# A change to a kernel

A Trainium2 kernel in raw Bass. Each change is traced through the code before it is run; then its result is given, and at the end why.

## The inputs

From the reference program:

~~~python
D_MODEL = 1024
BATCH = 1
SEQ = 1024
DEPTH = 1
ATT_HEADS = 4
ATT_QK_DIM = D_MODEL // 16
ATT_V_DIM = 2 * ATT_QK_DIM
ATT_WIDTH = ATT_HEADS * ATT_V_DIM
Q_COLS = ATT_HEADS * 2 * ATT_QK_DIM
Q_BLOCK = 128
LRU_WIDTH = D_MODEL // 4
LRU_BLOCKS = 4
LRU_BLOCK_DIM = LRU_WIDTH // LRU_BLOCKS
LRU_CONV = 4
LRU_C = 8.0
CONV_WIDTH = D_MODEL // 4
CONV_KERNEL = 31
COL_WIDTHS = (Q_COLS, Q_COLS, ATT_WIDTH, LRU_WIDTH, LRU_WIDTH, CONV_WIDTH, CONV_WIDTH)
IN_COLS = sum(COL_WIDTHS)
SPLIT_POINTS = tuple(sum(COL_WIDTHS[:i + 1]) for i in range(len(COL_WIDTHS) - 1))
V_START = 2 * Q_COLS
V_END = V_START + ATT_WIDTH
D_MIX = ATT_WIDTH + LRU_WIDTH + CONV_WIDTH
N_EXPERTS = 32
TOP_K = 4
D_EXPERT = D_MODEL
SWIGLU_LIMIT = 7.0
SWIGLU_ALPHA = 1.702
MOE_BLOCK = 128
LN_EPS = 1e-5
kernel_name = "hymba_style_diffattn_rglru_conformer_moe_deepnorm"
~~~

The reference program's inputs, by name, type and shape:

~~~text
x: float32 [1, 1024, 1024]
ln_in_g: float32 [1024]
ln_in_b: float32 [1024]
w_in: float32 [1, 1024, 2560]
lam_q1: float32 [1, 64]
lam_k1: float32 [1, 64]
lam_q2: float32 [1, 64]
lam_k2: float32 [1, 64]
subln_g: float32 [1, 128]
lru_conv_w: float32 [1, 4, 256]
lru_conv_b: float32 [1, 256]
lru_wa: float32 [1, 4, 64, 64]
lru_ba: float32 [1, 256]
lru_wx: float32 [1, 4, 64, 64]
lru_bx: float32 [1, 256]
lru_lambda: float32 [1, 256]
cf_conv_w: float32 [1, 31, 256]
cf_conv_b: float32 [1, 256]
cf_ln_g: float32 [1, 256]
cf_ln_b: float32 [1, 256]
w_out: float32 [1, 1024, 1024]
ln1_g: float32 [1, 1024]
ln1_b: float32 [1, 1024]
router_w: float32 [1, 1024, 32]
router_b: float32 [1, 32]
moe_w1: float32 [1, 32, 1024, 2048]
moe_b1: float32 [1, 32, 2048]
moe_w2: float32 [1, 32, 1024, 1024]
moe_b2: float32 [1, 32, 1024]
ln2_g: float32 [1, 1024]
ln2_b: float32 [1, 1024]
~~~

## The kernel

This version passes the check below. Parts that the changes do not touch are left out, as marked.

~~~python
import math
from contextlib import ExitStack
import concourse.bass as bass
from concourse import mybir
F32 = mybir.dt.float32
F32R = mybir.dt.float32r
F16 = mybir.dt.float16
BF16 = mybir.dt.bfloat16
I32 = mybir.dt.int32
U32 = mybir.dt.uint32
ALU = mybir.AluOpType
ACT = mybir.ActivationFunctionType
AX = mybir.AxisListType
P = 128
D = 1024
S = 1024
KT = D // P
TT = S // P
HALF = 512
EPS = 1e-5
ALPHA = 2.0 ** 0.25
HEADS = 4
DK = D // 16
DV = 2 * DK
# ... lines 25 to 29 left out
CT = GROUP // P
LRU_TAPS, CF_TAPS = 4, 31
LRU_C = 8.0
EXPERTS = 32
TOP_K = 4
LIMIT = 7.0
SWIGLU_ALPHA = 1.702
CAP = 256
PIECE = 256
HK = KT // 2
PIECES = 12
RAW = 3
SPLIT = 4
MAX_BLOCKS = (S * TOP_K + EXPERTS * CAP) // CAP
TABLE = MAX_BLOCKS + 1
TILES = (1, 2)
BIG = 1 << 20
IN_PIECES = ["cf_a", "cf_b", "lru_x", "lru_y", "v0", "v1", "q0", "q1", "k0", "k1"]
IN_COLUMN = {"q0": 0, "q1": 256, "k0": 512, "k1": 768, "v0": 1024, "v1": 1280,
             "lru_x": 1536, "lru_y": 1792, "cf_a": 2048, "cf_b": 2304}
FRONT_SLOTS = 4
ROW_LRU_W, ROW_LRU_B, ROW_BA, ROW_BX, ROW_LAMBDA = 0, 4, 5, 6, 7
ROW_CF_W, ROW_CF_B, ROW_CF_G, ROW_CF_BETA, CHAN_ROWS = 8, 39, 40, 41, 42
def evacuation_jobs():
    jobs = [("chan", "act"), ("dpar", "act")]
# ... lines 55 to 75 left out
    for t in range(TT + 1):
        if t < TT:
            jobs += [(("mix", t, c), "dve") for c in range(2)]
# ... lines 79 to 86 stand in the diff
                 cf_conv_w, cf_conv_b, cf_ln_g, cf_ln_b, w_out, ln1_g, ln1_b,
                 router_w, router_b, moe_w1, moe_b1, moe_w2, moe_b2, ln2_g, ln2_b, out):
    JOBS = evacuation_jobs()
# ... lines 90 to 92 left out
        for n, name in enumerate(name for name, by in JOBS if by == engine):
            ORDINAL[name] = n
    READER = dict(JOBS)
# ... lines 96 to 101 stand in the diff
    h1_tiles = h1_rows.rearrange("(t p) d -> p t d", p=P)
    w_in_v = w_in[0].rearrange("(k p) n -> p k n", p=P)
    w_out_v = w_out[0].rearrange("(k p) n -> p k n", p=P)
# ... lines 105 to 107 left out
    with ctx:
# ... lines 109 to 113 left out
        def sem(name):
            return ctx.enter_context(nc.semaphore(name))
        ring = sb("ring", [P, PIECES, KT * PIECE])
        h_res = sb("h_res", [P, TT, D])
        big = sb("big", [P, KT, S])
        scr = sb("scr", [P, 4, S])
        cfb = sb("cfb", [P, CT, S])
        lrx = sb("lrx", [P, CT, S])
        def slot(s):
# ... lines 123 to 128 stand in the diff
        qT = ring[:, 6:8, :].rearrange("p s (h t) -> p (s h) t", h=2)
        kT = ring[:, 8:10, :].rearrange("p s (h t) -> p (s h) t", h=2)
        v = ring[:, 10:12, :].rearrange("p s (t n) -> p (s t) n", n=HALF)
# ... lines 132 to 138 left out
        xc, ga, gx, mul = (scr[:, i, :] for i in range(4))
        alibi = scr[:, 2, :]
        h1T = big[:, 4, :].rearrange("p (k q) -> p k q", k=KT)
# ... lines 142 to 151 stand in the diff
            return nc.alloc_sbuf_tensor_at(name, shape, F32R, offset=at[base_name] + first * row)
        high = alias("high", ring, "ring", 4, [P, SPLIT, HK, HALF])
# ... lines 154 to 162 stand in the diff
        sig = scr[:, 1, :].rearrange("p (t n) -> p t n", t=2)
        lin = scr[:, 3, :].rearrange("p (t n) -> p t n", t=2)
        pick = scr[:, 2, :].bitcast(F16).rearrange("p (t s) -> p t s", t=TT)
        y_got = big[:, :, :].rearrange("p (b k) s -> p b k s", b=2)
        ident = sb("ident", [P, P])
# ... lines 168 to 170 left out
        before = sb("before", [P, P], BF16)
# ... lines 172 to 174 left out
        ones_r = sb("ones_r", [P, P], F32R)
# ... lines 176 to 200 left out
        gates = sb("gates", [P, TT, TOP_K])
        gsum = sb("gsum", [P, TT])
        rank_of = sb("rank_of", [P, EXPERTS, TT])
        rank_now = sb("rank_now", [P, TT])
        count = sb("count", [P, EXPERTS])
# ... lines 206 to 211 left out
        offset_f = sb("offset_f", [P, TABLE])
        left_f = sb("left_f", [P, TABLE])
        expert_i = sb("expert_i", [1, TABLE], I32)
# ... lines 215 to 218 left out
        first = sb("first", [P, EXPERTS])
# ... lines 220 to 223 left out
        iota_s = sb("iota_s", [P, CAP], F16)
        token_at = sb("token_at", [P, 2], I32)
        ps = ctx.enter_context(nc.psum_tensor("ps", [P, 8, HALF], F32))
        def bank(name):
            return ps[:, 4 + NUMBER[name] % 4, :]
        x_loaded = [sem(f"x_loaded{i}") for i in range(4)]
        params_loaded = sem("params_loaded")
        gate_w_loaded = sem("gate_w_loaded")
        gather_go = sem("gather_go")
# ... lines 233 to 239 stand in the diff
        act_step = sem("act_step")
        job_full = sem("job_full")
        read_by = {"act": sem("read_by_act"), "dve": sem("read_by_dve")}
# ... lines 243 to 274 left out
        h1_gain = sem("h1_gain")
        h1_ready = sem("h1_ready")
        h1_stored = sem("h1_stored")
# ... lines 278 to 284 stand in the diff
        slots_full = sem("slots_full")
        slots_ready = sem("slots_ready")
        x_got = sem("x_got")
        xT_full = sem("xT_full")
        xT_read = sem("xT_read")
        high_ready = sem("high_ready")
        low_by_dve = sem("low_by_dve")
        low_by_pool = sem("low_by_pool")
        xT_high_ready = sem("xT_high_ready")
# ... lines 294 to 301 left out
        y_read = sem("y_read")
        y_stored = sem("y_stored")
        rank_step = sem("rank_step")
# ... lines 305 to 311 stand in the diff
        fin_std = sem("fin_std")
        fin_norm = sem("fin_norm")
# ... lines 314 to 320 left out
            with eng.Else():
                body(TILES[1])
# ... lines 323 to 329 stand in the diff
            return g * (16 * PIECES // RAW) + 16 * (n // RAW + 1)
        def high_count(g, n):
            return g * PIECES + (n + 1)
        def wait_low(eng, g, n):
            if by_pool(n):
                eng.wait_ge(low_by_pool, g * (PIECES // RAW) + (n // RAW + 1))
            else:
                eng.wait_ge(low_by_dve, g * (2 * PIECES // RAW) + (2 * (n // RAW) + n % RAW + 1))
        def split_low(eng, ops, g, n):
            eng.wait_ge(high_ready, high_count(g, n))
            ops.tensor_tensor(low[:, n % SPLIT], raw[:, n % RAW], high[:, n % SPLIT].bitcast(F32),
                              ALU.subtract).then_inc(low_by_pool if by_pool(n) else low_by_dve, 1)
        block = ctx.enter_context(nc.Block())
        def full(eng, name):
            eng.wait_ge(job_full, NUMBER[name] + 1)
        def was_read(eng, name):
            eng.wait_ge(read_by[READER[name]], ORDINAL[name] + 1)
        @block.sync
        def _(sp):
            def w_in_piece(i):
# ... lines 350 to 353 left out
                sp.dma_start(slot(i % FRONT_SLOTS), w_in_v[:, :, c:c + PIECE]).then_inc(w_loaded[i % FRONT_SLOTS], 16)
            for i in range(4):
                sp.dma_start(x_in[:, 2 * i:2 * i + 2, :], x_tiles[:, 2 * i:2 * i + 2, :]).then_inc(x_loaded[i], 16)
            for i in range(len(IN_PIECES)):
                w_in_piece(i)
                if i == 1:
                    sp.dma_start(norm_rows[:, 0, :], ln_in_g.partition_broadcast(P)).then_inc(norm_loaded[0], 16)
                    sp.dma_start(norm_rows[:, 1, :], ln_in_b.partition_broadcast(P)).then_inc(norm_loaded[0], 16)
            for i in range(4):
                last = max(n for n in range(len(IN_PIECES)) if n % FRONT_SLOTS == i)
                full(sp, LAST_USE[IN_PIECES[last]])
                sp.dma_start(slot(i), w_out_v[:, :, i * PIECE:(i + 1) * PIECE]).then_inc(w_loaded[i], 16)
            full(sp, ("o",) + UNITS[-1])
# ... lines 367 to 373 stand in the diff
                    c, kh = (p // 2 % 2) * D + (p // 4) * HALF, p % 2
                    src = w1_v[e, :, HK * kh:HK * (kh + 1), c:c + HALF]
                else:
                    c, kh = (p % 2) * HALF, (p - 8) // 2
                    src = w2_v[e, :, HK * kh:HK * (kh + 1), c:c + HALF]
                if not isinstance(e, int):
                    src = src.rearrange("a p k n -> (a p) k n")
                sp.dma_start(raw[:, n % RAW], src).then_inc(raw_loaded[n % RAW], 16)
            for t in range(TT):
                sp.wait_ge(h1_ready, t + 1)
                sp.dma_start(h1_tiles[:, t, :], h_res[:, t, :]).then_inc(h1_stored, 16)
# ... lines 385 to 400 stand in the diff
            for t in range(TT):
                sp.wait_ge(out_ready, t + 1)
                sp.dma_start(out_tiles[:, t, :], h_res[:, t, :]).then_inc(out_stored, 16)
            sp.wait_ge(out_stored, 16 * TT)
            sp.wait_ge(h1_stored, 16 * TT)
        @block.gpsimd
        def _(pool):
            n = [0]
            def step(ins):
                n[0] += 1
                ins.then_inc(pool_step, 1)
                pool.wait_ge(pool_step, n[0])
# ... lines 413 to 416 left out
            for w, src in enumerate((lru_wa, lru_wx)):
                for i in range(CT):
                    for b in range(2):
                        pool.dma_start(gate_w[64 * b:64 * b + 64, w, i, 64 * b:64 * b + 64],
                                       src[0, 2 * i + b]).then_inc(gate_w_loaded, 16)
# ... lines 422 to 430 left out
            nc.gpsimd.iota(iota_s[:, :], pattern=[[1, CAP]], base=0, channel_multiplier=0,
                           allow_small_or_imprecise_dtypes=True)
# ... lines 433 to 439 stand in the diff
                step(nc.gpsimd.tensor_tensor(h_res[:, t, :], h_res[:, t, :], norm_rows[:, 0, :], ALU.mult))
                nc.gpsimd.tensor_tensor(h_res[:, t, :], h_res[:, t, :], norm_rows[:, 1, :],
# ... lines 442 to 452 left out
            def held():
                pool.sem_inc(gather_go, 1)
            def gather(g):
                for th in range(2):
                    pool.indirect_dma_start(
# ... lines 458 to 489 stand in the diff
                if t >= 2:
                    pool.wait_ge(summed, t - 1)
                for k in range(TOP_K):
# ... lines 493 to 497 left out
        def _(act):
            n = [0]
            def step(ins):
                n[0] += 1
                ins.then_inc(act_step, 1)
                act.wait_ge(act_step, n[0])
            loads = [
                (chan_rows[ROW_LRU_W:ROW_LRU_W + LRU_TAPS, :], lru_conv_w[0]), (chan_rows[ROW_LRU_B:ROW_LRU_B + 1, :], lru_conv_b),
                (chan_rows[ROW_BA:ROW_BA + 1, :], lru_ba), (chan_rows[ROW_BX:ROW_BX + 1, :], lru_bx),
                (chan_rows[ROW_LAMBDA:ROW_LAMBDA + 1, :], lru_lambda),
                (chan_rows[ROW_CF_W:ROW_CF_W + CF_TAPS, :], cf_conv_w[0]), (chan_rows[ROW_CF_B:ROW_CF_B + 1, :], cf_conv_b),
# ... lines 509 to 515 stand in the diff
            for dst, src in loads:
                act.dma_start(dst, src).then_inc(params_loaded, 16)
            def finish(ins, name):
                ins.then_inc(read_by["act"], 1)
# ... lines 520 to 542 left out
            nc.scalar.activation(soft[:, 3, :], soft[:, 2, :], ACT.Ln).then_inc(soft_s, 1)
            act.wait_ge(lam_s1, 1)
# ... lines 545 to 551 stand in the diff
                name = ("in", p, c, h)
                cols = slice(h * HALF, (h + 1) * HALF)
                full(act, name)
# ... lines 555 to 558 left out
                elif p == "lru_x":
                    finish(nc.scalar.copy(lrx[:, c, cols], bank(name)), name)
                elif p == "lru_y":
# ... lines 562 to 569 stand in the diff
                finish(nc.scalar.copy(v[:, t, :], bank(("v", t))), None)
            def gate_read(i):
                for w, dst, row in (("a", ga, ROW_BA), ("x", gx, ROW_BX)):
# ... lines 573 to 584 left out
                nc.scalar.activation(mul, mul, ACT.Sqrt).then_inc(root, 1)
# ... lines 586 to 595 left out
                    for h in range(2):
                        in_read(p, c, h)
# ... lines 598 to 603 stand in the diff
            for h in range(2):
                was_read(act, ("mean", h))
                nc.scalar.activation(cfa[:, :, h * HALF:(h + 1) * HALF], cfb[:, :, h * HALF:(h + 1) * HALF],
# ... lines 607 to 652 left out
            def h1T_read(t):
                for g in range(2):
                    full(act, ("h1T", t, g))
# ... lines 656 to 668 stand in the diff
                if n >= SPLIT:
                    act.wait_ge(piece_done, g * PIECES + (n - SPLIT + 1))
                nc.scalar.copy(high[:, n % SPLIT], raw[:, n % RAW]).then_inc(high_ready, 1)
            def xT_read_high(g, th):
                act.wait_ge(xT_full, g * 2 + (th + 1))
                nc.scalar.copy(xT_high[:, :, th * P:(th + 1) * P],
                               ps[:, 4 + 2 * th:6 + 2 * th, :].rearrange("p b (k n) -> p (b k) n", n=P))\
                    .then_inc(xT_high_ready, 1)
            for n in range(RAW):
# ... lines 678 to 691 stand in the diff
                left = act.value_load(left_i[0:1, bass.ds(g, 1)], min_val=-BIG, max_val=BIG)
                row = act.value_load(row_i[0:1, bass.ds(g, 1)], min_val=0, max_val=S * TOP_K)
                def body(tiles):
# ... lines 695 to 700 left out
                    def aT_read_high(c):
                        act.wait_ge(aT_full, g * 2 + (c + 1))
                        dst = act_high[:, HK * c:HK * (c + 1), 0:tiles * P].rearrange("p k (t n) -> p t k n", n=P)
                        src = ps[:, 4 + 2 * c:4 + 2 * c + tiles, :].rearrange("p t (k n) -> p t k n", n=P)
                        nc.scalar.copy(dst, src).then_inc(aT_high_ready, 1)
                    def y_take(c):
                        act.wait_ge(piece_done, g * PIECES + (11 + c))
                        nc.scalar.copy(y_out[:, 0:tiles, c * HALF:(c + 1) * HALF],
                                       ps[:, 2 * c:2 * c + tiles, :]).then_inc(y_read, 1)
# ... lines 710 to 730 left out
                    act.wait_ge(y_read, g * 2 + 4)
                    if tiles > 1:
                        act.dma_start(y_rows[bass.ds(row + P, P), :], y_out[:, 1, :]).then_inc(y_stored, 16)
                    else:
                        act.sem_inc(y_stored, 16)
                    act.dma_start(y_rows[bass.ds(row, P), :], y_out[:, 0, :]).then_inc(y_stored, 16)
# ... lines 737 to 744 left out
        def _(dve):
            V = nc.vector
            n = [0]
            def mark(ins):
                n[0] += 1
                ins.then_inc(dve_step, 1)
            def settle(behind=0):
                dve.wait_ge(dve_step, n[0] - behind)
            def step(ins):
                mark(ins)
                settle()
            def finish(ins):
                ins.then_inc(read_by["dve"], 1)
# ... lines 758 to 766 left out
            for hf in range(2):
                for t in range(4 * hf, 4 * hf + 4):
# ... lines 769 to 772 left out
                    else:
                        last.then_inc(mean_ready, 1)
# ... lines 775 to 777 left out
            dve.wait_ge(params_loaded, PARAM_LOADS)
# ... lines 779 to 829 left out
            V.engine_nop().then_inc(conv_out, 1)
# ... lines 831 to 837 left out
            def lru(i):
                dve.wait_ge(decays, i + 1)
                step(V.tensor_scalar(mul, mul, -1.0, 1.0, ALU.mult, ALU.add))
                V.tensor_scalar(mul, mul, 1e-30, None, ALU.max).then_inc(one_minus, 1)
# ... lines 842 to 860 left out
            V.tensor_tensor(cfb[:, 1, :], cfb[:, 1, :], cfa[:, 0, :], ALU.mult).then_inc(cf_scaled, 1)
# ... lines 862 to 911 left out
            def mix_read(t):
                for c in range(2):
                    full(dve, ("mix", t, c))
                    cols = slice(c * HALF, (c + 1) * HALF)
# ... lines 916 to 918 left out
                row_stats(h_res[:, t, :], t).then_inc(mix_mean, 1)
# ... lines 920 to 925 left out
                V.tensor_tensor(h_res[:, t, :], h_res[:, t, :], norm_rows[:, 1, :], ALU.add).then_inc(h1_ready, 1)
# ... lines 927 to 932 left out
            for t in range(TT):
                mix_read(t)
# ... lines 935 to 940 stand in the diff
            wide = [P, TT, EXPERTS]
            for k in range(TOP_K):
# ... lines 943 to 945 left out
            step(V.tensor_tensor(mask[:, :, :], one_hot[:, 0, :, :], one_hot[:, 1, :, :], ALU.add))
            step(V.tensor_tensor(mask[:, :, :], mask[:, :, :], one_hot[:, 2, :, :], ALU.add))
# ... lines 948 to 955 stand in the diff
            step(V.tensor_tensor_scan(ends[:, :], ones_t[:, 0:EXPERTS], blocks[:, :], 0.0, ALU.mult, ALU.add))
            mark(V.tensor_tensor(starts[:, :], ends[:, :], blocks[:, :], ALU.subtract))
# ... lines 958 to 964 left out
            step(V.tensor_tensor(cmp, iota_e[:, :].unsqueeze(1).broadcast_to(table),
                                 expert_f[:, :].unsqueeze(2).broadcast_to(table), ALU.is_equal))
            step(V.tensor_tensor(cmp, cmp, starts[:, :].unsqueeze(1).broadcast_to(table), ALU.mult))
# ... lines 968 to 973 stand in the diff
            step(V.tensor_reduce(left_f[:, :], cmp, AX.X, ALU.add))
            step(V.tensor_tensor(left_f[:, :], left_f[:, :], offset_f[:, :], ALU.add))
            mark(V.tensor_copy(left_i[:, :], left_f[0:1, :]))
            step(V.tensor_scalar(row_f[:, 0, :], left_f[:, :], float(CAP), None, ALU.min))
# ... lines 978 to 1035 stand in the diff
                after = dve.value_load(expert_i[0:1, bass.ds(g + 1, 1)], min_val=0, max_val=EXPERTS - 1)
                def body(tiles):
                    def clip(c, part):
                        dve.wait_ge(piece_done, g * PIECES + (4 * c + 2 * part + 2))
                        dst = (glu, lin)[part]
                        V.tensor_scalar(dst[:, 0:tiles, :], ps[:, 2 * part:2 * part + tiles, :], LIMIT,
                                        -LIMIT if part else None, ALU.min,
                                        ALU.max if part else ALU.bypass).then_inc(hidden_read, 1)
# ... lines 1044 to 1051 left out
                    def aT_read_low(c):
                        dve.wait_ge(aT_high_ready, g * 2 + (c + 1))
                        part = act_low[:, HK * c:HK * (c + 1), 0:tiles * P].rearrange("p k (t n) -> p t k n", n=P)
                        src = ps[:, 4 + 2 * c:4 + 2 * c + tiles, :].rearrange("p t (k n) -> p t k n", n=P)
                        rounded = act_high[:, HK * c:HK * (c + 1), 0:tiles * P].bitcast(F32)\
                            .rearrange("p k (t n) -> p t k n", n=P)
                        V.tensor_tensor(part, src, rounded, ALU.subtract).then_inc(aT_read, 1)
# ... lines 1059 to 1073 left out
                    split_low(dve, V, g, 12)
                    aT_read_low(1)
                    split_low(dve, V, g, 13)
# ... lines 1077 to 1082 stand in the diff
                        dve.wait_ge(got[4 * (t % 2) + k], 16 * (t // 2 + 1))
                        step(V.scalar_tensor_tensor(h_res[:, t, :], y_got[:, t % 2, k, :], gates[:, t, k:k + 1],
                                                    h_res[:, t, :], ALU.mult, ALU.add))
                    row_stats(h_res[:, t, :], t).then_inc(summed, 1)
# ... lines 1087 to 1089 left out
                if t:
                    dve.wait_ge(fin_normed, t)
                    step(V.tensor_tensor(h_res[:, t - 1, :], h_res[:, t - 1, :], norm_rows[:, 0, :], ALU.mult))
                    V.tensor_tensor(h_res[:, t - 1, :], h_res[:, t - 1, :], norm_rows[:, 1, :], ALU.add).then_inc(out_ready, 1)
        @block.tensor
        def _(pe):
            T = nc.tensor
            def begin(name):
                if NUMBER[name] >= 4:
                    was_read(pe, JOBS[NUMBER[name] - 4][0])
            def end(ins):
                ins.then_inc(job_full, 1)
            pe.wait_ge(const_ready, 1)
            pe.wait_ge(params_loaded, PARAM_LOADS)
            for i in range(CT):
                last = T.transpose(bank("chan")[:, i * CHAN_ROWS:(i + 1) * CHAN_ROWS], chan_rows[:, i * P:(i + 1) * P],
# ... lines 1106 to 1108 left out
            def hT_write(hf):
                for k in range(KT):
                    begin(("hT", hf, k))
                    for t in range(4):
                        if not k:
                            pe.wait_ge(normed, 4 * hf + t + 1)
                        last = T.transpose(bank(("hT", hf, k))[:, t * P:(t + 1) * P],
# ... lines 1116 to 1121 left out
            def in_write(p, c, h):
# ... lines 1123 to 1125 left out
                for k in range(KT):
                    last = T.matmul(bank(name), w[:, k, c * P:(c + 1) * P], hT[:, k, h * HALF:(h + 1) * HALF],
                                    start=k == 0, stop=k == KT - 1)
                end(last)
            def v_write(t):
                begin(("v", t))
                for c in range(2):
                    w = loaded(f"v{c}")
                    for k in range(KT):
                        last = T.matmul(bank(("v", t))[:, c * PIECE:(c + 1) * PIECE], hT[:, k, t * P:(t + 1) * P],
# ... lines 1136 to 1189 left out
            def scores(u):
                h, q = UNITS[u]
                for c in range(2):
# ... lines 1193 to 1198 left out
                    last.then_inc(score_full, 1)
# ... lines 1200 to 1234 left out
            def mix_write(t):
                for c in range(2):
                    begin(("mix", t, c))
                    for i in (2 * c, 2 * c + 1):
                        if not t:
                            pe.wait_ge(w_loaded[i], BEFORE[i])
                        for k in range(KT):
                            src = oT[:, k, :] if k < 4 else lrx[:, k - 4, :] if k < 6 else cfb[:, k - 6, :]
                            last = T.matmul(bank(("mix", t, c))[:, (i % 2) * PIECE:(i % 2 + 1) * PIECE],
                                            src[:, t * P:(t + 1) * P], slot(i)[:, k, :], start=k == 0, stop=k == KT - 1)
                    end(last)
            def route(t):
                pe.wait_ge(h1_ready, t + 1)
                for g in range(2):
                    begin(("h1T", t, g))
                    for k in range(4 * g, 4 * g + 4):
                        last = T.transpose(bank(("h1T", t, g))[:, (k % 4) * P:(k % 4 + 1) * P],
# ... lines 1252 to 1255 left out
                for k in range(KT):
                    last = T.matmul(bank(("logit", t))[:, 0:EXPERTS], h1T[:, k, :], router[:, k, :],
# ... lines 1258 to 1269 left out
            for t in range(TT + 1):
                dst = bank("rank")[:, t * EXPERTS:(t + 1) * EXPERTS]
                for s in range(t):
                    last = T.matmul(dst, ones[:, :], mask_b[:, s, :], start=s == 0, stop=t == TT and s == TT - 1)
                if t < TT:
                    last = T.matmul(dst, before[:, :], mask_b[:, t, :], start=t == 0, stop=True)
            end(last)
            def slots_write(g):
                pe.wait_ge(pick_ready, g + 1)
                for th in range(2):
                    for t in range(TT):
                        last = T.matmul(ps[:, 7, th:th + 1], pick[:, t, th * P:(th + 1) * P], token_no[:, t:t + 1],
                                        start=t == 0, stop=t == TT - 1)
                last.then_inc(slots_full, 1)
            def xT_write(th):
                for k in range(KT):
                    last = T.transpose(ps[:, 4 + 2 * th + k // 4, (k % 4) * P:(k % 4 + 1) * P],
                                       x_rows[:, th, k * P:(k + 1) * P], ident[:, :])
# ... lines 1288 to 1310 stand in the diff
                def body(tiles):
                    def piece(p):
                        wait_low(pe, g, p)
                        if p < 8:
                            part, kh, (x_high, x_low) = p // 2 % 2, p % 2, (xT_high, xT_low)
                            if not kh and p < 4:
                                pe.wait_ge(y_read, g * 2 + (part + 1))
                            elif not kh:
                                pe.wait_ge(hidden_read, g * 4 + (part + 1))
                        else:
                            part, kh, (x_high, x_low) = p % 2, (p - 8) // 2, (act_high, act_low)
                            if not kh:
                                pe.wait_ge(hidden_read, g * 4 + (part + 3))
                            if not part:
                                pe.wait_ge(aT_read, g * 2 + (kh + 1))
# ... lines 1326 to 1341 stand in the diff
                        for t in range(tiles):
                            for k in range(HK):
                                last = T.transpose(ps[:, 4 + 2 * c + t, k * P:(k + 1) * P],
                                                   lin[:, t, k * P:(k + 1) * P], ident[:, :])
                        last.then_inc(aT_full, 1)
                    pe.wait_ge(xT_read, g * 2 + 2)
# ... lines 1348 to 1360 left out
                    pe.wait_ge(xT_read, g * 2 + 4)
# ... lines 1362 to 1385 left out
~~~

## The check

Each version is built for the chip and then run in the instruction-level simulator with its race detector on. The run must end, and the outputs must be finite and agree with the reference within bounds. A version can fail by a data race, a semaphore race, a deadlock, NaN or inf, wrong values, a read of memory that it has not written, or a refusal by the build. The simulator fills memory that was never written with NaN and refuses most reads of bytes that still belong to an earlier tile.

## Change 1, to the kernel above

~~~diff
--- before.py
+++ after.py
@@ -79,8 +79,6 @@
         if t:
             jobs += [(("h1T", t - 1, g), "act") for g in range(2)] + [(("logit", t - 1), "dve")]
     jobs += [("rank", "dve")]
-    for t in range(TT):
-        jobs += [(("gT", t), "act")] + [(("b2", t, c), "dve") for c in range(2)]
     return jobs
 def hybrid_layer(nc, x, ln_in_g, ln_in_b, w_in, lam_q1, lam_k1, lam_q2, lam_k2, subln_g,
                  lru_conv_w, lru_conv_b, lru_wa, lru_ba, lru_wx, lru_bx, lru_lambda,
@@ -96,6 +94,7 @@
     UNITS = [(h, q) for h in range(HEADS) for q in range(TT)]
     h1_rows = nc.dram_tensor("h1_rows", [S, D], F32).ap()
     b1_parts = nc.dram_tensor("b1_parts", [EXPERTS, 2, 2 * D], F32).ap()
+    b2_parts = nc.dram_tensor("b2_parts", [EXPERTS, 2, D], F32).ap()
     y_rows = nc.dram_tensor("y_rows", [S * TOP_K + CAP, D], F32).ap()
     x_tiles = x[0].rearrange("(t p) d -> p t d", p=P)
     out_tiles = out[0].rearrange("(t p) d -> p t d", p=P)
@@ -123,6 +122,7 @@
             return ring[:, s, :].rearrange("p (k n) -> p k n", k=KT)
         x_in = ring[:, 6:10, :].rearrange("p s (t d) -> p (s t) d", d=D)
         b1_rows = ring[0:EXPERTS, 10, :]
+        b2_rows = ring[0:EXPERTS, 11, D:2 * D]
         chan_rows = ring[0:CHAN_ROWS, 11, 0:GROUP]
         dpar_rows = ring[0:2 * KT + 1, 11, GROUP:GROUP + P]
         lam_in = ring[:, 11, HALF:HALF + 4 * DK].rearrange("p (a n) -> p a n", a=4)
@@ -142,10 +142,8 @@
         one_hot = big[:, 5, :].rearrange("p (k t e) -> p k t e", k=TOP_K, e=EXPERTS)
         cmp = big[:, 6:8, :].rearrange("p a s -> p (a s)")[:, 0:TABLE * EXPERTS]\
             .rearrange("p (g e) -> p g e", e=EXPERTS)
-        b2_rows = scr[0:EXPERTS, 3, :]
         by_expert = big[:, 4, :].rearrange("p (a t e) -> p a t e", a=4, e=EXPERTS)
-        mask, gate_m, rows_at = by_expert[:, 0], by_expert[:, 1], by_expert[:, 2]
-        gate_t = big[0:EXPERTS, 3, 0:2 * P].rearrange("p (a n) -> p a n", a=2)
+        mask, ranks, rows_at = by_expert[:, 0], by_expert[:, 1], by_expert[:, 2]
         mask_b = big[:, 4, 3 * TT * EXPERTS:].bitcast(BF16)[:, 0:TT * EXPERTS].rearrange("p (t e) -> p t e", e=EXPERTS)
         def alias(name, base, base_name, first, shape):
             row = 4 * math.prod(base.shape[2:])
@@ -154,9 +152,10 @@
         low = alias("low", ring, "ring", 8, [P, SPLIT, HK, HALF])
         xT_high, xT_low, act_high, act_low = (
             alias(name, big, "big", 2 * i, [P, KT, CAP]) for i, name in enumerate(("xT_high", "xT_low", "act_high", "act_low")))
-        b1_now = alias("b1_now", cfb, "cfb", 0, [P, 2 * D])
+        bias_now = alias("bias_now", cfb, "cfb", 0, [P, 2, 2, HALF])
         raw = ring[:, 0:RAW, :].rearrange("p s (k n) -> p s k n", k=HK)
         b1_split = [low[0:EXPERTS, i].rearrange("p k n -> p (k n)") for i in range(2)]
+        b2_split = [high[0:EXPERTS, 2].rearrange("p k n -> p (k n)")[:, i * D:(i + 1) * D] for i in range(2)]
         x_rows = ring[:, RAW, :].rearrange("p (t d) -> p t d", d=D)
         y_out = lrx
         glu = scr[:, 0, :].rearrange("p (t n) -> p t n", t=2)
@@ -233,7 +232,6 @@
         w_loaded = [sem(f"w_loaded{i}") for i in range(FRONT_SLOTS)]
         raw_loaded = [sem(f"raw_loaded{i}") for i in range(RAW)]
         norm_loaded = [sem(f"norm_loaded{i}") for i in range(3)]
-        b2_loaded = sem("b2_loaded")
         const_ready = sem("const_ready")
         pool_step = sem("pool_step")
         dve_step = sem("dve_step")
@@ -278,7 +276,7 @@
         gate_diff = sem("gate_diff")
         gate_exp = sem("gate_exp")
         mask_ready = sem("mask_ready")
-        gate_m_ready = sem("gate_m_ready")
+        alpha_ready = sem("alpha_ready")
         tables_ready = sem("tables_ready")
         resid_ready = sem("resid_ready")
         pick_ready = sem("pick_ready")
@@ -305,7 +303,7 @@
         b1_high = sem("b1_high")
         b1_low = sem("b1_low")
         b1_stored = sem("b1_stored")
-        b1_loaded = sem("b1_loaded")
+        bias_loaded = [sem(f"bias_loaded{i}") for i in range(3)]
         ones_r_ready = sem("ones_r_ready")
         got = [sem(f"got{i}") for i in range(8)]
         summed = sem("summed")
@@ -323,7 +321,7 @@
         LAST_USE = {p: ("v", TT - 1) if p[0] == "v" else ("in", p, CT - 1, 1) for p in IN_PIECES}
         USES = [sum(n % FRONT_SLOTS == i for n in range(len(IN_PIECES))) for i in range(FRONT_SLOTS)]
         BEFORE = [16 * (uses + 1) for uses in USES]
-        PARAM_LOADS = 16 * 19
+        PARAM_LOADS = 16 * 20
         def by_pool(n):
             return n % RAW == RAW - 1
         def raw_count(g, n):
@@ -367,7 +365,6 @@
             sp.wait_ge(score_read, 2 * len(UNITS))
             sp.dma_start(norm_rows[:, 0, :], ln1_g[0].partition_broadcast(P)).then_inc(norm_loaded[1], 16)
             sp.dma_start(norm_rows[:, 1, :], ln1_b[0].partition_broadcast(P)).then_inc(norm_loaded[1], 16)
-            sp.dma_start(b2_rows, moe_b2[0]).then_inc(b2_loaded, 16)
             def expert_piece(e, n):
                 p = n % PIECES
                 if p < 8:
@@ -385,16 +382,16 @@
             full(sp, ("mix", TT - 1, 1))
             for n in range(RAW):
                 expert_piece(0, n)
+            wait_low(sp, 0, 0)
+            expert_piece(0, RAW)
             sp.wait_ge(tables_ready, 1)
             total = sp.value_load(ends_i[0:1, EXPERTS - 1:EXPERTS], min_val=EXPERTS, max_val=MAX_BLOCKS)
             with sp.Fori(0, total) as g:
                 now = sp.value_load(expert_i[0:1, bass.ds(g, 1)], min_val=0, max_val=EXPERTS - 1)
                 after = sp.value_load(expert_i[0:1, bass.ds(g + 1, 1)], min_val=0, max_val=EXPERTS - 1)
-                for n in range(RAW, RAW + PIECES):
+                for n in range(RAW + 1, RAW + 1 + PIECES):
                     wait_low(sp, g, n - RAW)
                     expert_piece(bass.ds(now if n < PIECES else after, 1), n)
-            wait_low(sp, total, 0)
-            expert_piece(0, RAW)
             sp.wait_ge(y_stored, total * 32 + 32)
             sp.dma_start(norm_rows[:, 0, :], ln2_g[0].partition_broadcast(P)).then_inc(norm_loaded[2], 16)
             sp.dma_start(norm_rows[:, 1, :], ln2_b[0].partition_broadcast(P)).then_inc(norm_loaded[2], 16)
@@ -433,7 +430,8 @@
             nc.gpsimd.iota(token_no[:, :], pattern=[[P, TT]], base=0, channel_multiplier=1,
                            allow_small_or_imprecise_dtypes=True).then_inc(const_ready, 1)
             pool.wait_ge(b1_high, 1)
-            nc.gpsimd.tensor_tensor(b1_split[1], b1_rows, b1_split[0].bitcast(F32), ALU.subtract).then_inc(b1_low, 1)
+            nc.gpsimd.tensor_tensor(b1_split[1], b1_rows, b1_split[0].bitcast(F32), ALU.subtract)
+            nc.gpsimd.tensor_tensor(b2_split[1], b2_rows, b2_split[0].bitcast(F32), ALU.subtract).then_inc(b1_low, 1)
             pool.wait_ge(norm_loaded[0], 32)
             full(pool, ("hT", 1, KT - 1))
             for t in range(TT):
@@ -458,32 +456,45 @@
                         out=x_rows[:, th, :], out_offset=None, in_=h1_rows[:, :],
                         in_offset=bass.IndirectOffsetOnAxis(ap=token_at[:, th:th + 1], axis=0)
                     ).then_inc(x_got, 16)
+            def load_b1(src, half):
+                pool.dma_start(bias_now[0:2, :, half, :], src.rearrange("r (a h n) -> r a h n", a=2, h=2)[:, :, half, :])\
+                    .then_inc(bias_loaded[half], 16)
             pool.wait_ge(h1_stored, 16 * TT)
             full(pool, ("mix", TT - 1, 1))
-            split_low(pool, nc.gpsimd, 0, 2)
-            pool.wait_ge(b1_stored, 32)
-            pool.dma_start(b1_now[0:2, :], b1_parts[0, :, :]).then_inc(b1_loaded, 16)
+            split_low(pool, nc.gpsimd, 0, 0)
+            split_low(pool, nc.gpsimd, 0, 1)
             pool.wait_ge(slots_ready, 1)
             gather(0)
+            split_low(pool, nc.gpsimd, 0, 2)
+            pool.wait_ge(b1_stored, 64)
+            load_b1(b1_parts[0, :, :], 0)
+            split_low(pool, nc.gpsimd, 0, 3)
             pool.wait_ge(tables_ready, 1)
             total = pool.value_load(ends_i[0:1, EXPERTS - 1:EXPERTS], min_val=EXPERTS, max_val=MAX_BLOCKS)
             with pool.Fori(0, total) as g:
+                now = pool.value_load(expert_i[0:1, bass.ds(g, 1)], min_val=0, max_val=EXPERTS - 1)
+                after = pool.value_load(expert_i[0:1, bass.ds(g + 1, 1)], min_val=0, max_val=EXPERTS - 1)
+                def of(parts, e):
+                    return parts[bass.ds(e, 1), :, :].rearrange("a r n -> (a r) n")
+                pool.wait_ge(y_read, g * 2 + 2)
+                held()
+                load_b1(of(b1_parts, now), 1)
                 split_low(pool, nc.gpsimd, g, 5)
                 pool.wait_ge(xT_full, g * 2 + 2)
                 pool.wait_ge(slots_ready, g + 2)
                 held()
                 gather(g + 1)
                 split_low(pool, nc.gpsimd, g, 8)
-                split_low(pool, nc.gpsimd, g, 11)
-                after = pool.value_load(expert_i[0:1, bass.ds(g + 1, 1)], min_val=0, max_val=EXPERTS - 1)
                 pool.wait_ge(piece_done, g * PIECES + 7)
                 held()
-                pool.dma_start(b1_now[0:2, :], b1_parts[bass.ds(after, 1), :, :].rearrange("a r n -> (a r) n"))\
-                    .then_inc(b1_loaded, 16)
+                pool.dma_start(bias_now[0:2, :, 1, :], of(b2_parts, now).rearrange("r (c n) -> r c n", c=2))\
+                    .then_inc(bias_loaded[2], 16)
+                load_b1(of(b1_parts, after), 0)
+                split_low(pool, nc.gpsimd, g, 11)
                 split_low(pool, nc.gpsimd, g, 14)
             pool.wait_ge(xT_read, total * 2 + 2)
             pool.wait_ge(x_got, total * 32 + 32)
-            pool.wait_ge(b1_loaded, total * 16 + 16)
+            pool.wait_ge(bias_loaded[0], total * 16 + 16)
             pool.wait_ge(y_stored, total * 32 + 32)
             held()
             for t in range(TT):
@@ -509,7 +520,7 @@
                 (chan_rows[ROW_CF_G:ROW_CF_G + 1, :], cf_ln_g), (chan_rows[ROW_CF_BETA:ROW_CF_BETA + 1, :], cf_ln_b),
                 (dpar_rows[0:KT, :], ln_in_g.rearrange("(k p) -> k p", p=P)),
                 (dpar_rows[KT:2 * KT, :], ln_in_b.rearrange("(k p) -> k p", p=P)),
-                (dpar_rows[2 * KT:2 * KT + 1, :], subln_g), (b1_rows, moe_b1[0]),
+                (dpar_rows[2 * KT:2 * KT + 1, :], subln_g), (b1_rows, moe_b1[0]), (b2_rows, moe_b2[0]),
                 (router[:, :, :], router_w[0].rearrange("(k p) e -> p k e", p=P)),
                 (router_bias[:, :], router_b[0].partition_broadcast(P)),
             ] + [(lam_in[:, i, :], a[0].partition_broadcast(P)) for i, a in enumerate((lam_q1, lam_k1, lam_q2, lam_k2))]
@@ -545,7 +556,8 @@
             nc.scalar.activation(lam_s[:, 2:4], lam_s[:, 0:2], ACT.Exp).then_inc(lam_s1, 1)
             for k in range(1, KT, 2):
                 hT_read(0, k)
-            nc.scalar.copy(b1_split[0], b1_rows).then_inc(b1_high, 1)
+            nc.scalar.copy(b1_split[0], b1_rows)
+            nc.scalar.copy(b2_split[0], b2_rows).then_inc(b1_high, 1)
             act.wait_ge(const_ready, 2)
             nc.scalar.copy(ones_r[0:2, :], ones[0:2, :]).then_inc(ones_r_ready, 1)
             def in_read(p, c, h):
@@ -562,8 +574,8 @@
                     finish(nc.scalar.activation(lry[:, c, cols], bank(name), ACT.Gelu_apprx_tanh), name)
                 else:
                     dst = qT if p[0] == "q" else kT
-                    if (p, c, h) == ("k0", 0, 0):
-                        act.wait_ge(b1_stored, 32)
+                    if (p, c, h) == ("q0", 0, 0):
+                        act.wait_ge(b1_stored, 64)
                     finish(nc.scalar.copy(dst[:, 2 * int(p[1]) + c, cols], bank(name)), name)
             def v_read(t):
                 full(act, ("v", t))
@@ -598,6 +610,7 @@
             act.wait_ge(b1_low, 1)
             for i in range(2):
                 act.dma_start(b1_parts[:, i, :], b1_split[i].bitcast(F32)).then_inc(b1_stored, 16)
+                act.dma_start(b2_parts[:, i, :], b2_split[i].bitcast(F32)).then_inc(b1_stored, 16)
             for t in range(6):
                 v_read(t)
             gate_read(0)
@@ -656,13 +669,13 @@
                     finish(nc.scalar.copy(h1T[:, 4 * g:4 * g + 4, :],
                                           bank(("h1T", t, g)).rearrange("p (k q) -> p k q", q=P)), None)
             for t in range(TT):
+                if t:
+                    h1T_read(t - 1)
                 act.wait_ge(mix_mean, t + 1)
                 nc.scalar.activation(std[:, t:t + 1], mv[:, t, 1:2], ACT.Sqrt, bias=eps_t[:, 0:1]).then_inc(mix_std, 1)
                 act.wait_ge(mix_norm, t + 1)
                 nc.scalar.activation(h_res[:, t, :], h_res[:, t, :], ACT.Identity, bias=shift[:, t:t + 1],
                                      scale=inv[:, t:t + 1]).then_inc(mix_normed, 1)
-                if t:
-                    h1T_read(t - 1)
             h1T_read(TT - 1)
             def split_high(g, n):
                 act.wait_ge(raw_loaded[n % RAW], raw_count(g, n))
@@ -678,14 +691,14 @@
                 split_high(0, n)
             act.wait_ge(gate_diff, 1)
             nc.scalar.activation(gates[:, :, :], gates[:, :, :], ACT.Exp).then_inc(gate_exp, 1)
-            for t in range(TT):
-                full(act, ("gT", t))
-                finish(nc.scalar.copy(gate_t[:, t % 2, :], bank(("gT", t))[0:EXPERTS, 0:P]), None)
             nc.scalar.copy(pad[:, 3:4], eps_t[:, :]).then_inc(y_read, 2)
             nc.scalar.copy(pad[:, 4:5], eps_t[:, :]).then_inc(y_stored, 32)
             split_high(0, RAW)
             for th in range(2):
                 xT_read_high(0, th)
+            act.wait_ge(h1_stored, 16 * TT)
+            for t in range(TT):
+                nc.scalar.mul(h_res[:, t, :], h_res[:, t, :], ALPHA).then_inc(alpha_ready, 1)
             act.wait_ge(tables_ready, 1)
             total = act.value_load(ends_i[0:1, EXPERTS - 1:EXPERTS], min_val=EXPERTS, max_val=MAX_BLOCKS)
             with act.Fori(0, total) as g:
@@ -935,6 +948,24 @@
                 if t:
                     logit_read(t - 1)
             logit_read(TT - 1)
+            def pick_rows(g, ranks_now):
+                wide_s = [P, TT, CAP]
+                V.tensor_tensor(pick, iota_s[:, :].unsqueeze(1).broadcast_to(wide_s),
+                                ranks_now.unsqueeze(2).broadcast_to(wide_s), ALU.is_equal).then_inc(pick_ready, 1)
+            def pick_block(g, expert):
+                own = rank_of[:, bass.ds(expert, 1), :].rearrange("p e t -> p (e t)")
+                V.tensor_scalar(rank_now[:, :], own, offset_f[:, bass.ds(g, 1)], None, ALU.add).then_inc(rank_step, 1)
+                dve.wait_ge(rank_step, g)
+                pick_rows(g, rank_now[:, :])
+            def slots_read(g):
+                dve.wait_ge(slots_full, g + 1)
+                V.tensor_copy(token_at[:, :], ps[:, 7, 0:2]).then_inc(slots_ready, 1)
+            def xT_read_low(g):
+                for th in range(2):
+                    dve.wait_ge(xT_high_ready, g * 2 + (th + 1))
+                    V.tensor_tensor(xT_low[:, :, th * P:(th + 1) * P],
+                                    ps[:, 4 + 2 * th:6 + 2 * th, :].rearrange("p b (k n) -> p (b k) n", n=P),
+                                    xT_high[:, :, th * P:(th + 1) * P].bitcast(F32), ALU.subtract).then_inc(xT_read, 1)
             V.tensor_tensor(gates[:, :, :], best[:, :, 0:TOP_K], best[:, :, 0:1].broadcast_to([P, TT, TOP_K]),
                             ALU.subtract).then_inc(gate_diff, 1)
             step(V.tensor_copy(chosen[:, :, :], best_at[:, :, 0:TOP_K]))
@@ -948,8 +979,14 @@
             step(V.tensor_tensor(mask[:, :, :], mask[:, :, :], one_hot[:, 3, :, :], ALU.add))
             V.tensor_copy(mask_b[:, :, :], mask[:, :, :]).then_inc(mask_ready, 1)
             full(dve, "rank")
-            ranks = bank("rank")[:, 0:TT * EXPERTS].rearrange("p (t e) -> p t e", e=EXPERTS)
-            step(V.tensor_copy(count[:, :], bank("rank")[:, TT * EXPERTS:(TT + 1) * EXPERTS]))
+            mark(V.tensor_copy(ranks, bank("rank")[:, 0:TT * EXPERTS].rearrange("p (t e) -> p t e", e=EXPERTS)))
+            finish(V.tensor_copy(count[:, :], bank("rank")[:, TT * EXPERTS:(TT + 1) * EXPERTS]))
+            settle()
+            step(V.scalar_tensor_tensor(rank_of[:, :, :].rearrange("p e t -> p t e"), ranks, 1.0, mask[:, :, :],
+                                        ALU.add, ALU.mult))
+            step(V.tensor_scalar(rank_of[:, :, :], rank_of[:, :, :], -1.0, None, ALU.add))
+            pick_rows(0, rank_of[:, 0, :])
+            was_read(dve, "rank")
             step(V.tensor_scalar(blocks[:, :], count[:, :], float(CAP), 1.0, ALU.is_gt, ALU.add))
             step(V.scalar_tensor_tensor(blocks[:, :], count[:, :], 2.0 * CAP, blocks[:, :], ALU.is_gt, ALU.add))
             step(V.scalar_tensor_tensor(blocks[:, :], count[:, :], 3.0 * CAP, blocks[:, :], ALU.is_gt, ALU.add))
@@ -968,6 +1005,7 @@
             step(V.tensor_reduce(offset_f[:, :], cmp, AX.X, ALU.add))
             step(V.tensor_tensor(offset_f[:, :], offset_f[:, :], iota_g[:, :], ALU.subtract))
             step(V.tensor_scalar(offset_f[:, :], offset_f[:, :], float(CAP), None, ALU.mult))
+            slots_read(0)
             step(V.tensor_tensor(cmp, iota_e[:, :].unsqueeze(1).broadcast_to(table),
                                  expert_f[:, :].unsqueeze(2).broadcast_to(table), ALU.is_equal))
             step(V.tensor_tensor(cmp, cmp, count[:, :].unsqueeze(1).broadcast_to(table), ALU.mult))
@@ -978,58 +1016,21 @@
             step(V.tensor_tensor_scan(row_f[:, 1, :], ones_t[:, :], row_f[:, 0, :], 0.0, ALU.mult, ALU.add))
             step(V.tensor_tensor(row_f[:, 1, :], row_f[:, 1, :], row_f[:, 0, :], ALU.subtract))
             mark(V.tensor_copy(row_i[:, :], row_f[0:1, 1, :]))
-            step(V.scalar_tensor_tensor(rank_of[:, :, :].rearrange("p e t -> p t e"), ranks, 1.0, mask[:, :, :],
-                                        ALU.add, ALU.mult))
-            step(V.tensor_scalar(rank_of[:, :, :], rank_of[:, :, :], -1.0, None, ALU.add))
+            xT_read_low(0)
+            settle()
+            V.engine_nop().then_inc(tables_ready, 1)
             step(V.tensor_tensor_scan(first[:, :], ones_t[:, 0:EXPERTS], count[:, :], 0.0, ALU.mult, ALU.add))
             step(V.tensor_tensor(first[:, :], first[:, :], count[:, :], ALU.subtract))
-            finish(V.tensor_tensor(rows_at[:, :, :], ranks, first[:, :].unsqueeze(1).broadcast_to(wide), ALU.add))
-            was_read(dve, "rank")
+            step(V.tensor_tensor(rows_at[:, :, :], ranks, first[:, :].unsqueeze(1).broadcast_to(wide), ALU.add))
             for k in range(TOP_K):
                 step(V.tensor_tensor(cmp[:, 0:TT, :], one_hot[:, k, :, :], rows_at[:, :, :], ALU.mult))
                 step(V.tensor_reduce(dest[:, :, k], cmp[:, 0:TT, :], AX.X, ALU.add))
             step(V.tensor_copy(dest_i[:, :, :], dest[:, :, :]))
-            V.engine_nop().then_inc(tables_ready, 1)
-            def pick_block(g, expert):
-                own = rank_of[:, bass.ds(expert, 1), :].rearrange("p e t -> p (e t)")
-                V.tensor_scalar(rank_now[:, :], own, offset_f[:, bass.ds(g, 1)], None, ALU.add).then_inc(rank_step, 1)
-                dve.wait_ge(rank_step, g + 1)
-                wide_s = [P, TT, CAP]
-                V.tensor_tensor(pick, iota_s[:, :].unsqueeze(1).broadcast_to(wide_s),
-                                rank_now[:, :].unsqueeze(2).broadcast_to(wide_s), ALU.is_equal).then_inc(pick_ready, 1)
-            def slots_read(g):
-                dve.wait_ge(slots_full, g + 1)
-                V.tensor_copy(token_at[:, :], ps[:, 7, 0:2]).then_inc(slots_ready, 1)
-            def xT_read_low(g):
-                for th in range(2):
-                    dve.wait_ge(xT_high_ready, g * 2 + (th + 1))
-                    V.tensor_tensor(xT_low[:, :, th * P:(th + 1) * P],
-                                    ps[:, 4 + 2 * th:6 + 2 * th, :].rearrange("p b (k n) -> p (b k) n", n=P),
-                                    xT_high[:, :, th * P:(th + 1) * P].bitcast(F32), ALU.subtract).then_inc(xT_read, 1)
-            expert = dve.value_load(expert_i[0:1, 0:1], min_val=0, max_val=EXPERTS - 1)
-            pick_block(0, expert)
-            slots_read(0)
-            split_low(dve, V, 0, 0)
-            split_low(dve, V, 0, 1)
             dve.wait_ge(gate_exp, 1)
             step(V.tensor_reduce(gsum[:, :], gates[:, :, :], AX.X, ALU.add))
             step(V.reciprocal(gsum[:, :], gsum[:, :]))
             step(V.tensor_tensor(gates[:, :, :], gates[:, :, :], gsum[:, :].unsqueeze(2).broadcast_to([P, TT, TOP_K]), ALU.mult))
-            for k in range(TOP_K):
-                mark(V.tensor_tensor(one_hot[:, k, :, :], one_hot[:, k, :, :], gates[:, :, k:k + 1].broadcast_to(wide), ALU.mult))
-            settle()
-            step(V.tensor_tensor(gate_m[:, :, :], one_hot[:, 0, :, :], one_hot[:, 1, :, :], ALU.add))
-            step(V.tensor_tensor(gate_m[:, :, :], gate_m[:, :, :], one_hot[:, 2, :, :], ALU.add))
-            V.tensor_tensor(gate_m[:, :, :], gate_m[:, :, :], one_hot[:, 3, :, :], ALU.add).then_inc(gate_m_ready, 1)
-            dve.wait_ge(h1_stored, 16 * TT)
-            for t in range(TT):
-                for c in range(2):
-                    full(dve, ("b2", t, c))
-                    cols = slice(c * HALF, (c + 1) * HALF)
-                    finish(V.scalar_tensor_tensor(h_res[:, t, cols], h_res[:, t, cols], ALPHA, bank(("b2", t, c)),
-                                                  ALU.mult, ALU.add))
-            split_low(dve, V, 0, 3)
-            xT_read_low(0)
+            dve.wait_ge(low_by_dve, 3)
             total = dve.value_load(ends_i[0:1, EXPERTS - 1:EXPERTS], min_val=EXPERTS, max_val=MAX_BLOCKS)
             with dve.Fori(0, total) as g:
                 left = dve.value_load(left_i[0:1, bass.ds(g, 1)], min_val=-BIG, max_val=BIG)
@@ -1077,6 +1078,7 @@
                     split_low(dve, V, g, 15)
                 by_tiles(dve, left, body)
             dve.wait_ge(norm_loaded[2], 32)
+            dve.wait_ge(alpha_ready, TT)
             for t in range(TT + 1):
                 if t < TT:
                     for k in range(TOP_K):
@@ -1288,23 +1290,11 @@
                 last.then_inc(xT_full, 1)
             was_read(pe, "rank")
             slots_write(0)
-            for t in range(TT):
-                begin(("gT", t))
-                if not t:
-                    pe.wait_ge(gate_m_ready, 1)
-                end(T.transpose(bank(("gT", t))[0:EXPERTS, 0:P], gate_m[:, t, :], ident[:, :]))
-                was_read(pe, ("gT", t))
-                if not t:
-                    pe.wait_ge(b2_loaded, 16)
-                for c in range(2):
-                    begin(("b2", t, c))
-                    end(T.matmul(bank(("b2", t, c)), gate_t[:, t % 2, :], b2_rows[:, c * HALF:(c + 1) * HALF],
-                                 start=True, stop=True))
-            was_read(pe, ("b2", TT - 1, 1))
             pe.wait_ge(x_got, 32)
             for th in range(2):
                 xT_write(th)
             pe.wait_ge(ones_r_ready, 1)
+            pe.wait_ge(tables_ready, 1)
             total = pe.value_load(ends_i[0:1, EXPERTS - 1:EXPERTS], min_val=EXPERTS, max_val=MAX_BLOCKS)
             with pe.Fori(0, total) as g:
                 left = pe.value_load(left_i[0:1, bass.ds(g, 1)], min_val=-BIG, max_val=BIG)
@@ -1326,16 +1316,20 @@
                         for t in range(tiles):
                             dst = ps[:, 2 * part + t, :]
                             if p < 8 and not kh:
-                                c = part * D + (p // 4) * HALF
-                                if not p and not t:
-                                    pe.wait_ge(b1_loaded, g * 16 + 16)
-                                T.matmul(dst, ones_r[0:2, :], b1_now[0:2, c:c + HALF], start=True, stop=False)
+                                if not part and not t:
+                                    pe.wait_ge(bias_loaded[p // 4], g * 16 + 16)
+                                T.matmul(dst, ones_r[0:2, :], bias_now[0:2, part, p // 4, :], start=True, stop=False)
                             for k in range(HK):
                                 tokens = (slice(None), HK * kh + k, slice(t * P, (t + 1) * P))
                                 w_high, w_low = high[:, p % SPLIT, k, :], low[:, p % SPLIT, k, :]
                                 T.matmul(dst, x_high[tokens], w_high, start=p >= 8 and not kh and not k, stop=False)
                                 T.matmul(dst, x_high[tokens], w_low, start=False, stop=False)
-                                last = T.matmul(dst, x_low[tokens], w_high, start=False, stop=kh == 1 and k == HK - 1)
+                                last = T.matmul(dst, x_low[tokens], w_high, start=False,
+                                                stop=p < 8 and kh == 1 and k == HK - 1)
+                            if p >= 8 and kh:
+                                if not part and not t:
+                                    pe.wait_ge(bias_loaded[2], g * 16 + 16)
+                                last = T.matmul(dst, ones_r[0:2, :], bias_now[0:2, part, 1, :], start=False, stop=True)
                         last.then_inc(piece_done, 1)
                     def aT_write(c):
                         pe.wait_ge(act_rows, g * 2 + (c + 1))
~~~

### Trace

1. Hunks in order.
- JOBS loses the gT and b2 jobs, so "rank" is last. DRAM gains `b2_parts`.
- `b2_rows` moves to ring slot 11, columns 1024..2047. `gate_m`'s bytes (big row 4) become `ranks`; `gate_t` goes.
- `b1_now` becomes `bias_now` [P,2,2,512] on cfb; `b2_split` lies in high slot 2 (ring slot 6).
- Semaphores: `b2_loaded`, `gate_m_ready`, `b1_loaded` out; `alpha_ready`, `bias_loaded[3]` in. PARAM_LOADS is 16 * 20.
- SP loads piece 3 before its loop, then pieces 4..15.
- Pool splits b2, does low pieces 0..3, and loads three biases.
- ACT copies and stores b2, waits 64 at q0, reads h1T earlier, and scales h_res.
- DVE copies ranks, picks block 0 early, and signals `tables_ready` earlier.
- PE drops gT/b2, waits `tables_ready`, and adds a b2 matmul.

2. Staging space. Slot 11 holds chan_rows 0..255, dpar 256..383, lam_in 512..767 and now b2_rows 1024..2047: disjoint. `loads` gains one entry, matching 19 to 20. `v` overlays slots 10 and 11, but ACT passes `act.wait_ge(b1_low, 1)` before its first printed `v_read`. b1_low sits on the second Pool subtract only. Does it cover the first? Each Q7 core runs its share in order, and completion needs all eight cores, as the Trainium skill's GPSIMD page says; the second cannot finish before the first.

3. `b2_split[0]` in ring slot 6 was x_in tiles 0 and 1. ACT writes it right after `b1_split[0]` in slot 8, tiles 4 and 5. The normalising lines are left out; the existing write already falls on later tiles at that point. qT later covers slots 6 and 7, kT 8 and 9. The wait on `b1_stored` 64 moves from k0 to q0, which comes earlier in IN_PIECES, so it guards both. Four DMAs of 16 make 64. They are issued ahead of `v_read`; the exact place of the q0 reads is left out.

4. mix loop on ACT: does `h1T_read(t-1)` first deadlock? At t=1 it needs h1T(0,0) and h1T(0,1). PE issues mix(1) first; mix(1) waits only for older jobs. `route(0)` waits h1_ready 1, from DVE `mix_read(0)`, which needed ACT's trip 0 only. At t=5: h1T(4,1) needs the job four back, logit(3), read by DVE after mix_read(4), which ACT's trip 4 has served. mix(5,1) needs h1T(3,0), read at the start of ACT's trip 4. No cycle, and ACT's order of job reads is unchanged.

5. rank. `mark` on ranks, `finish` on count, then `settle()`: ranks has landed before rank_of uses it. `was_read(dve, "rank")` precedes the first use of count. The one `finish` keeps the ordinal right. ranks writes big row 4, columns 256..511; h1T's last reader, logit 7, is finished by then, and mask_b starts at 768.

6. `pick_rows(0, rank_of[:, 0, :])`: is block 0 always expert 0 with offset zero? blocks is `is_gt` plus 1.0, at least one each, so yes. rank_of is -1 for unselected tokens, never equal to an iota. rank_step now receives g increments by block g, and the wait became `dve.wait_ge(rank_step, g)`: block 1 waits 1, block 32 waits 32. pick_ready still counts one per block.

7. PSUM. `was_read(pe, ("b2", ...))` went; who frees banks 4..7 for `xT_write`? The last four jobs, h1T(7,0), h1T(7,1), logit 7 and rank, fill them. rank read on DVE implies logit read, and the logit matmul implies both h1T reads. Bank 7's slot columns are read before slots_ready, the gather, and `pe.wait_ge(x_got, 32)`. Closed.

8. Low splits on Pool. split_low(0,0), (0,1), (0,3) raise low_by_dve to 1, 2, 3, and (0,2) raises low_by_pool to 1. DVE passes `dve.wait_ge(low_by_dve, 3)` before its loop, so its fourth increment is ordered after Pool's three: no wait can be met by the wrong producer. Chain: Pool low 0, SP piece 3 into raw 0 (count 32), ACT high 3, Pool low 3. ACT's high 3 comes after gate_diff, raised before DVE needs any rank. No loop.

9. SP loop: n=4..15 waits low 1..12. Low 12 at g counts 8g+9, equal to low 0 of g+1. n=15 uses `after`, p=3, slot 0. The former post-loop load is the last trip's n=15, so ACT's count of pieces is kept.

10. tables_ready precedes the dest work; can somebody overwrite one_hot, cmp, rows_at or ranks in big rows 4..7? act_high and act_low overlay them. Their writes follow aT_full, which needs act_rows, downstream of DVE's `clip` in the loop, and DVE does all dest work first. xT takes rows 0..3 only. `settle()` before the nop covers left_i and row_i. dest_i is used after Pool's wait on xT_read total*2+2, with total at least 32, so after in-loop DVE work.

11. Biases. src column a*1024+h*512 lands in bias_now[a, h], read as [part, p//4]: right. The dtype change F32 to float32r goes on the Pool queue, where the skill's DMA page allows a cast. Half 1 is shared by b1 (p=4, 6) and b2 (p=10, 11). b2's load waits piece_done 12g+7, so pieces 0..6 are done. The next b1 half-1 load waits y_read 2g+2: initial 2 plus two per trip, so y was taken after pieces 10 and 11. Half 0 is reloaded after p=2 is done. Counts: g=0 needs 16 on each; [0] has its preload; at g=31 each needs 512 and gets it.

12. Does the new y_read wait stall Pool for ever? It needs ACT's previous-trip y_take, fed by low 11 and b2, both issued by Pool in that trip. Moving low 11 after piece_done 7 is harmless, since of Pool's lows pieces 0..6 need only 2 and 5, and on the first trip also 0, 1 and 3, which Pool issues before its loop.

13. Accumulation: p≥8 starts at kh=0, k=0; the bias matmul closes with stop=True in pieces 10 and 11, K=2 summing high and low. With gates normalised, gating y+b2 equals the old gate_m times b2. h_res is scaled by ALPHA on ACT after h1_stored 128, once, and DVE waits `alpha_ready` TT before summing.

14. Weighing: no fault found. The riskiest access is the shared half 1 of bias_now, closed by `pool.wait_ge(piece_done, g * PIECES + 7)` and `pool.wait_ge(y_read, g * 2 + 2)`. What remains is the left-out reading order around q0 and x_in. The forecast is a pass.

Verdict before the run: it passes the check (chance of passing: 86 in 100).

### Result

The version passed the check.

## Why change 1 passed

A near version failed with a semaphore race:

~~~text
SemaphoreRace: DVE (I-2753) increments semaphore 172:low_by_dve from 3 to 4 and is not ordered after SP (I-5552)'s wait for it >= 3, which can be met by Pool (I-371) (incremented it to 3) and also by this update: on hardware the wait may pass after either.
~~~

From that version to this one:

~~~diff
--- before.py
+++ after.py
@@ -1031,4 +1031,5 @@
             step(V.reciprocal(gsum[:, :], gsum[:, :]))
             step(V.tensor_tensor(gates[:, :, :], gates[:, :, :], gsum[:, :].unsqueeze(2).broadcast_to([P, TT, TOP_K]), ALU.mult))
+            dve.wait_ge(low_by_dve, 3)
             total = dve.value_load(ends_i[0:1, EXPERTS - 1:EXPERTS], min_val=EXPERTS, max_val=MAX_BLOCKS)
             with dve.Fori(0, total) as g:
~~~

The near version broke at the hand-over of `low_by_dve`. In the kernel before the change DVE itself ran `split_low(dve, V, 0, 0)`, `(0, 1)` and `(0, 3)`, so its own program order put increments 1, 2 and 3 ahead of the fourth. The change gives all three to Pool, and DVE keeps increments from the fourth on, low piece 4 of the first trip.

`wait_low(sp, 0, 3)` computes 2*(3//3) + 3%3 + 1 = 3. Without the added wait, DVE's update could be counted while Pool's third was still outstanding. That is what the message says of SP's wait for `>= 3`: it can be met by Pool or by DVE's increment "from 3 to 4". The piece waited for is piece 3, and SP loads piece 6 behind that wait. SP could then refill `raw` slot 0 while Pool still reads it (not run).

`dve.wait_ge(low_by_dve, 3)` before the loop closes this. Only Pool produces the first three increments, so DVE adds its fourth when the count already stands at 3, and no wait for 3 can depend on it. The rule behind the message: an increment that a wait did not count races with it when the wait can also be met by it in place of a counted one, and it is ordered neither after the wait nor after the increments that the wait counted. The two versions differ by that one line. The pass does not settle chip behaviour.

The trace in hindsight. The forecast was right. Step 8 decided it: it counts Pool's 1, 2, 3 and names `dve.wait_ge(low_by_dve, 3)` as what orders DVE's fourth. The near version's run confirms that this line is needed. Step 14 ranked the shared half of `bias_now` as riskiest instead; its guards hold in the passing run, but no run shown takes them away.

Recounted: 8g+9 for low 12, 512 at g=31, 32 for raw piece 3, 64 for `b1_stored`; all agree. One detail of step 3 is false: `b2_split[0]` is only the first 1024 columns of ring slot 6, which is x_in tile 0, and `b2_split[1]` is tile 1. Its argument does not depend on that. Step 3 rested partly on left-out lines about the order of x_in and q0 reads, as it said, and step 10's chain through `act_rows` has left-out producers. The pass settles the doubt over step 3 for the simulator.

To carry over. When a change moves the first increments of a counting semaphore to another engine, check that the engine keeping the later increments adds its own only after the moved ones, or after every wait that counts the moved ones.
